# Six-deep buffering of the dense-phase expert tables, with two gather buffers given up and the mask loads moved

A Trainium2 kernel in raw Bass, reviewed for correctness before it was run.

## The reference

~~~python
import math
import jax, jax.numpy as jnp
from jax import lax
import numpy as np
D_MODEL = 1024
BATCH = 1
SEQ = 1024
DEPTH = 1
D_MIX = D_MODEL
D_SSM = D_MIX // 2
SSM_GROUP = 16
N_SSM_GROUPS = D_SSM // SSM_GROUP
SSM_STATE = 64
D_ATTN = D_MIX - D_SSM
N_HEADS = 8
QK_NOPE_DIM = 64
QK_ROPE_DIM = 32
QK_HEAD_DIM = QK_NOPE_DIM + QK_ROPE_DIM
V_HEAD_DIM = D_ATTN // N_HEADS
Q_LORA_RANK = 256
KV_LORA_RANK = 128
ROPE_THETA = 10000.0
Q_BLOCK = 128
D_IN_PROJ = D_SSM + Q_LORA_RANK + KV_LORA_RANK + QK_ROPE_DIM
PEER_HEADS = 8
PEER_N_KEYS = 128
PEER_N_EXPERTS = PEER_N_KEYS * PEER_N_KEYS
PEER_TOPK = 16
PEER_QUERY_DIM = 256
PEER_HALF = PEER_QUERY_DIM // 2
TOKEN_CHUNK = 128
N_ADA = 6
EPS = 1e-6
kernel_name = 'hybrid_s5_mla_peer_block'
def rms_norm(x, gain):
    xf = x.astype(jnp.float32)
    y = xf * lax.rsqrt(jnp.mean(xf * xf, axis=-1, keepdims=True) + EPS)
    return (y * gain.astype(jnp.float32)).astype(x.dtype)
def apply_rope(x, positions):
    half = QK_ROPE_DIM // 2
    inv_freq = ROPE_THETA ** (-jnp.arange(half, dtype=jnp.float32) / half)
    ang = positions.astype(jnp.float32)[:, :, None, None] * inv_freq
    cos, sin = jnp.cos(ang), jnp.sin(ang)
    xf = x.astype(jnp.float32)
    x1, x2 = xf[..., :half], xf[..., half:]
    return jnp.concatenate([x1 * cos - x2 * sin, x2 * cos + x1 * sin], axis=-1).astype(x.dtype)
def _complex_scan_combine(e1, e2):
    a1r, a1i, b1r, b1i = e1
    a2r, a2i, b2r, b2i = e2
    ar = a2r * a1r - a2i * a1i
    ai = a2r * a1i + a2i * a1r
    br = a2r * b1r - a2i * b1i + b2r
    bi = a2r * b1i + a2i * b1r + b2i
    return (ar, ai, br, bi)
def s5_group(u, lam_re, lam_im, log_dt, b_re, b_im, c_re, c_im, d_skip, w_glu, b_glu):
    dtype = u.dtype
    bsz, seq, _ = u.shape
    uf = u.astype(jnp.float32).reshape(bsz, seq, N_SSM_GROUPS, SSM_GROUP)
    lr = lam_re.astype(jnp.float32)
    li = lam_im.astype(jnp.float32)
    dt = jnp.exp(log_dt.astype(jnp.float32))[:, None]
    mag = jnp.exp(lr * dt)
    ar = mag * jnp.cos(li * dt)
    ai = mag * jnp.sin(li * dt)
    den = lr * lr + li * li
    nr, ni = ar - 1.0, ai
    coef_r = ((nr * lr + ni * li) / den)[..., None]
    coef_i = ((ni * lr - nr * li) / den)[..., None]
    br_, bi_ = b_re.astype(jnp.float32), b_im.astype(jnp.float32)
    bbar_r = coef_r * br_ - coef_i * bi_
    bbar_i = coef_r * bi_ + coef_i * br_
    bu_r = jnp.einsum('gpc,bsgc->bsgp', bbar_r, uf)
    bu_i = jnp.einsum('gpc,bsgc->bsgp', bbar_i, uf)
    a_r = jnp.broadcast_to(ar[None, None], (1, seq, N_SSM_GROUPS, SSM_STATE))
    a_i = jnp.broadcast_to(ai[None, None], (1, seq, N_SSM_GROUPS, SSM_STATE))
    _, _, xr, xi = lax.associative_scan(_complex_scan_combine, (a_r, a_i, bu_r, bu_i), axis=1)
    y = (jnp.einsum('gcp,bsgp->bsgc', c_re.astype(jnp.float32), xr)
         - jnp.einsum('gcp,bsgp->bsgc', c_im.astype(jnp.float32), xi)
         + d_skip.astype(jnp.float32) * uf)
    y = jax.nn.gelu(y.reshape(bsz, seq, D_SSM))
    y = y * jax.nn.sigmoid(y @ w_glu.astype(jnp.float32) + b_glu.astype(jnp.float32))
    return y.astype(dtype)
def mla_group(c_q, c_kv, k_rope_raw, positions, q_a_norm, w_uq, kv_a_norm, w_ukv, q_norm, k_norm):
    bsz, seq, _ = c_q.shape
    q = (rms_norm(c_q, q_a_norm) @ w_uq).reshape(bsz, seq, N_HEADS, QK_HEAD_DIM)
    kv = (rms_norm(c_kv, kv_a_norm) @ w_ukv).reshape(bsz, seq, N_HEADS, QK_NOPE_DIM + V_HEAD_DIM)
    k_nope, v = kv[..., :QK_NOPE_DIM], kv[..., QK_NOPE_DIM:]
    k_rope = jnp.broadcast_to(k_rope_raw[:, :, None, :], (bsz, seq, N_HEADS, QK_ROPE_DIM))
    k = jnp.concatenate([k_nope, k_rope], axis=-1)
    q = rms_norm(q, q_norm)
    k = rms_norm(k, k_norm)
    q = jnp.concatenate([q[..., :QK_NOPE_DIM], apply_rope(q[..., QK_NOPE_DIM:], positions)], axis=-1)
    k = jnp.concatenate([k[..., :QK_NOPE_DIM], apply_rope(k[..., QK_NOPE_DIM:], positions)], axis=-1)
    q = q.transpose(0, 2, 1, 3)
    k = k.transpose(0, 2, 1, 3)
    v = v.transpose(0, 2, 1, 3)
    scale = QK_HEAD_DIM ** -0.5
    kpos = jnp.arange(seq)
    def attend_block(i):
        start = i * Q_BLOCK
        qb = lax.dynamic_slice_in_dim(q, start, Q_BLOCK, axis=2)
        s = jnp.einsum('bhqd,bhkd->bhqk', qb, k, preferred_element_type=jnp.float32) * scale
        qpos = start + jnp.arange(Q_BLOCK)
        s = jnp.where(kpos[None, :] <= qpos[:, None], s, -jnp.inf)
        p = jax.nn.softmax(s, axis=-1).astype(v.dtype)
        return jnp.einsum('bhqk,bhkd->bhqd', p, v)
    out = lax.map(attend_block, jnp.arange(seq // Q_BLOCK))
    return out.transpose(1, 0, 3, 2, 4).reshape(bsz, seq, N_HEADS * V_HEAD_DIM)
def peer_ffn(h, w_query, sub_keys, expert_down, expert_up):
    bsz, seq, d = h.shape
    chunks = h.reshape((bsz * seq) // TOKEN_CHUNK, TOKEN_CHUNK, d)
    def chunk_fn(hc):
        q = (hc @ w_query).reshape(TOKEN_CHUNK, PEER_HEADS, 2, PEER_HALF)
        s = jnp.einsum('thpd,pkd->thpk', q, sub_keys, preferred_element_type=jnp.float32)
        s1, i1 = lax.top_k(s[:, :, 0], PEER_TOPK)
        s2, i2 = lax.top_k(s[:, :, 1], PEER_TOPK)
        cand = (s1[..., :, None] + s2[..., None, :]).reshape(TOKEN_CHUNK, PEER_HEADS, PEER_TOPK * PEER_TOPK)
        top_s, top_c = lax.top_k(cand, PEER_TOPK)
        e1 = jnp.take_along_axis(i1, top_c // PEER_TOPK, axis=-1)
        e2 = jnp.take_along_axis(i2, top_c % PEER_TOPK, axis=-1)
        idx = e1 * PEER_N_KEYS + e2
        g = jax.nn.softmax(top_s, axis=-1).astype(hc.dtype)
        u = expert_down[idx]
        a = jax.nn.gelu(jnp.einsum('thkd,td->thk', u, hc))
        return jnp.einsum('thk,thkd->td', g * a, expert_up[idx])
    return lax.map(chunk_fn, chunks).reshape(bsz, seq, d)
def hybrid_layer(x, c, positions, w_ada, b_ada, norm_mix, norm_ffn, w_in,
                 lam_re, lam_im, log_dt, b_re, b_im, c_re, c_im, d_skip, w_glu, b_glu,
                 q_a_norm, w_uq, kv_a_norm, w_ukv, q_norm, k_norm,
                 out_norm_ssm, out_norm_attn, w_out,
                 w_query, sub_keys, expert_down, expert_up):
    mod = (jax.nn.silu(c) @ w_ada + b_ada)[:, None, :]
    shift_m, scale_m, gate_m, shift_f, scale_f, gate_f = jnp.split(mod, N_ADA, axis=-1)
    h = rms_norm(x, norm_mix) * (1.0 + scale_m) + shift_m
    proj = h @ w_in
    u_ssm, c_q, c_kv, k_rope_raw = jnp.split(
        proj, [D_SSM, D_SSM + Q_LORA_RANK, D_SSM + Q_LORA_RANK + KV_LORA_RANK], axis=-1)
    y_ssm = s5_group(u_ssm, lam_re, lam_im, log_dt, b_re, b_im, c_re, c_im, d_skip, w_glu, b_glu)
    y_attn = mla_group(c_q, c_kv, k_rope_raw, positions, q_a_norm, w_uq, kv_a_norm, w_ukv, q_norm, k_norm)
    y = jnp.concatenate([rms_norm(y_ssm, out_norm_ssm), rms_norm(y_attn, out_norm_attn)], axis=-1) @ w_out
    x = x + gate_m * y
    h2 = rms_norm(x, norm_ffn) * (1.0 + scale_f) + shift_f
    return x + gate_f * peer_ffn(h2, w_query, sub_keys, expert_down, expert_up)
def setup_inputs(seed: int = 0) -> dict:
    key = jax.random.key(seed)
    ks = jax.random.split(key, 40)
    L = DEPTH
    def nrm(k, shape, scale):
        return jax.random.normal(k, shape, jnp.float32) * scale
    def gain(k, shape):
        return 1.0 + 0.01 * jax.random.normal(k, shape, jnp.float32)
    G, P, C = N_SSM_GROUPS, SSM_STATE, SSM_GROUP
    n_idx = jnp.arange(P, dtype=jnp.float32)
    lam_im = jnp.broadcast_to(math.pi * n_idx, (L, G, P)) + 0.01 * jax.random.normal(ks[8], (L, G, P), jnp.float32)
    log_dt = jax.random.uniform(ks[9], (L, G), jnp.float32, math.log(1e-3), math.log(1e-1))
    positions = jnp.tile(jnp.arange(SEQ, dtype=jnp.int32)[None, :], (BATCH, 1))
    return {
        'x': nrm(ks[0], (BATCH, SEQ, D_MODEL), 1.0),
        'c': nrm(ks[1], (BATCH, D_MODEL), 1.0),
        'positions': positions,
        'w_ada': nrm(ks[2], (L, D_MODEL, N_ADA * D_MODEL), 0.5 * D_MODEL ** -0.5),
        'b_ada': nrm(ks[3], (L, N_ADA * D_MODEL), 0.01),
        'norm_mix': gain(ks[4], (L, D_MODEL)),
        'norm_ffn': gain(ks[5], (L, D_MODEL)),
        'w_in': nrm(ks[6], (L, D_MODEL, D_IN_PROJ), D_MODEL ** -0.5),
        'lam_re': -0.5 + 0.01 * jax.random.normal(ks[7], (L, G, P), jnp.float32),
        'lam_im': lam_im,
        'log_dt': log_dt,
        'b_re': nrm(ks[10], (L, G, P, C), C ** -0.5),
        'b_im': nrm(ks[11], (L, G, P, C), C ** -0.5),
        'c_re': nrm(ks[12], (L, G, C, P), P ** -0.5),
        'c_im': nrm(ks[13], (L, G, C, P), P ** -0.5),
        'd_skip': nrm(ks[14], (L, G, C), 1.0),
        'w_glu': nrm(ks[15], (L, D_SSM, D_SSM), D_SSM ** -0.5),
        'b_glu': nrm(ks[16], (L, D_SSM), 0.01),
        'q_a_norm': gain(ks[17], (L, Q_LORA_RANK)),
        'w_uq': nrm(ks[18], (L, Q_LORA_RANK, N_HEADS * QK_HEAD_DIM), Q_LORA_RANK ** -0.5),
        'kv_a_norm': gain(ks[19], (L, KV_LORA_RANK)),
        'w_ukv': nrm(ks[20], (L, KV_LORA_RANK, N_HEADS * (QK_NOPE_DIM + V_HEAD_DIM)), KV_LORA_RANK ** -0.5),
        'q_norm': gain(ks[21], (L, QK_HEAD_DIM)),
        'k_norm': gain(ks[22], (L, QK_HEAD_DIM)),
        'out_norm_ssm': gain(ks[23], (L, D_SSM)),
        'out_norm_attn': gain(ks[24], (L, D_ATTN)),
        'w_out': nrm(ks[25], (L, D_MIX, D_MODEL), D_MIX ** -0.5),
        'w_query': nrm(ks[26], (L, D_MODEL, PEER_HEADS * PEER_QUERY_DIM), D_MODEL ** -0.5),
        'sub_keys': nrm(ks[27], (L, 2, PEER_N_KEYS, PEER_HALF), PEER_HALF ** -0.5),
        'expert_down': nrm(ks[28], (L, PEER_N_EXPERTS, D_MODEL), D_MODEL ** -0.5),
        'expert_up': nrm(ks[29], (L, PEER_N_EXPERTS, D_MODEL), 0.5),
    }
def reference(x, c, positions, w_ada, b_ada, norm_mix, norm_ffn, w_in,
              lam_re, lam_im, log_dt, b_re, b_im, c_re, c_im, d_skip, w_glu, b_glu,
              q_a_norm, w_uq, kv_a_norm, w_ukv, q_norm, k_norm,
              out_norm_ssm, out_norm_attn, w_out,
              w_query, sub_keys, expert_down, expert_up):
    for l in range(DEPTH):
        x = hybrid_layer(x, c, positions, w_ada[l], b_ada[l], norm_mix[l], norm_ffn[l], w_in[l],
                         lam_re[l], lam_im[l], log_dt[l], b_re[l], b_im[l], c_re[l], c_im[l],
                         d_skip[l], w_glu[l], b_glu[l],
                         q_a_norm[l], w_uq[l], kv_a_norm[l], w_ukv[l], q_norm[l], k_norm[l],
                         out_norm_ssm[l], out_norm_attn[l], w_out[l],
                         w_query[l], sub_keys[l], expert_down[l], expert_up[l])
    return x
_drawn_inputs = setup_inputs
def setup_inputs(seed=0):
    import zlib
    import numpy as np
    out = dict(_drawn_inputs(seed))
    spreads = {}
    factors = {'b_ada': 3.497,
     'norm_mix': 8.0,
     'norm_ffn': 20.707,
     'lam_re': 64.0,
     'b_glu': 29.241,
     'q_a_norm': 8.0,
     'kv_a_norm': 8.0,
     'q_norm': 8.0,
     'k_norm': 8.0,
     'out_norm_ssm': 38.778,
     'out_norm_attn': 37.497}
    for name, (base, spread) in spreads.items():
        noise = np.random.default_rng([zlib.crc32(name.encode()), seed]).standard_normal(out[name].shape)
        drawn = base * np.exp(spread * noise) if base else spread * noise
        out[name] = __import__('jax').numpy.asarray(drawn.astype(out[name].dtype))
    for name, factor in factors.items():
        out[name] = (out[name] * factor).astype(out[name].dtype)
    return out
~~~

## The kernel before

This version passed the check below.

Parts that the change does not touch are left out, as marked.

~~~python
import math
from contextlib import ExitStack
import numpy as np
import concourse.bass as bass
from concourse import mybir
FP32 = mybir.dt.float32
U32 = mybir.dt.uint32
I32 = mybir.dt.int32
ALU = mybir.AluOpType
ACT = mybir.ActivationFunctionType
AX = mybir.AxisListType
P = 128
D = 1024
KD = D // P
SEQ = 1024
NT = SEQ // P
DS = 512
KS = DS // P
G, NP, C = 32, 64, 16
T2 = G // 2
L = P // C
NC = SEQ // L
H = 8
DN, DR, DV = 64, 32, 64
DQK = DN + DR
HALF = DR // 2
QL, KL = 256, 128
DPROJ = DS + QL + KL + DR
PH, PK, TOPK = 8, 128, 16
EPS = 1e-6
TWO_PI = 2 * math.pi
# ... lines 32 to 34 left out
ROUND = 1.5 * 2 ** 23
PI_LOW = 3.1415925
BIG = 24704
KB = 1024
V_C, V_NM, V_NF, V_BA, V_QA, V_KVA, V_OS, V_OA, V_BG, V_END = 0, 8, 16, 24, 72, 74, 75, 79, 83, 87
SHIFT_M, SCALE_M, GATE_M, SHIFT_F, SCALE_F, GATE_F = 0, 8, 16, 24, 32, 40
# ... lines 41 to 51 left out
class Store:
    def __init__(self, nc):
        self.own = {n: Chain(None, nc.alloc_semaphore(name=f"own_{n}")) for n in ("dve", "pool")}
    def chain(self, eng, name):
        self.own[name].eng = eng
        return self.own[name]
def place(nc, name, shape, kb, dt=FP32):
    return nc.alloc_sbuf_tensor_at(name, shape, dt, offset=BIG + int(kb * KB))
def banks(ctx, nc, name, n):
    return [ctx.enter_context(nc.psum_tensor(f"{name}{i}", [P, 512], FP32)) for i in range(n)]
# ... lines 62 to 72 left out
def phase_ab(nc, A, S):
    ctx = ExitStack()
    S.ident = nc.alloc_sbuf_tensor("ident", [P, P], FP32)
    S.cols = nc.alloc_sbuf_tensor("cols", [P, V_END + 3 * T2], FP32)
    S.vec = S.cols[:, 0:V_END]
    S.mod = nc.alloc_sbuf_tensor("mod", [P, 48], FP32)
    S.a_m = nc.alloc_sbuf_tensor("a_m", [P, KD], FP32)
    S.a_f = nc.alloc_sbuf_tensor("a_f", [P, KD], FP32)
    S.rope = nc.alloc_sbuf_tensor("rope", [P, 2, NT, HALF], FP32)
    S.gqk = nc.alloc_sbuf_tensor("gqk", [P, 2, DQK], FP32)
    S.gcol = nc.alloc_sbuf_tensor("gcol", [DQK, 2], FP32)
    S.eps = nc.alloc_sbuf_tensor("eps", [P, 1], FP32)
    S.ssa = nc.alloc_sbuf_tensor("ssa", [P, NT], FP32)
# ... lines 86 to 93 left out
    MW = DPROJ - DS
# ... lines 95 to 111 left out
    NR = len(wada)
# ... lines 113 to 117 left out
    small = lambda *a: ctx.enter_context(nc.sbuf_tensor(*a))
# ... lines 119 to 131 left out
    r_kept = nc.dram_tensor("r_kept", (SEQ,), FP32, kind="Internal").ap()
    PIECES = ((0, 1), (1, 3), (3, 5), (5, 8))
    PIECE_OF = [n for n, (first, end) in enumerate(PIECES) for _ in range(first, end)]
# ... lines 135 to 139 left out
    ROWS = [SCALE_M + k for k in range(KD)] + [SHIFT_M + k for k in range(KD)]
    WIDE = 4
    with ctx:
# ... lines 143 to 147 left out
        def sem(n):
            S.first_sems.append(nc.alloc_semaphore(name=n))
# ... lines 150 to 169 left out
        def _(sp):
# ... lines 171 to 174 left out
            def row_load(n):
                if n >= NR:
                    sp.wait_ge(w_used, n - NR + 1)
                sp.dma_start(wada[n % NR][:], w[ROWS[n]]).then_inc(w_in[n % NR], 16)
            for n, (first, end) in enumerate(PIECES):
                row_load(first)
# ... lines 181 to 398 left out
        def _(dve):
            v = nc.vector
            ch = S.chain(dve, "dve")
            def weigh_row(n):
                dve.wait_ge(w_in[n % NR], 16 * (n // NR + 1))
                wb = wada[n % NR][:]
                b = ROWS[n]
# ... lines 406 to 576 left out
def phase_c(nc, A, S):
    TQ = 4
    W = TQ * NC
    S.yst = place(nc, "yst", [P, NT, KS, P], 183)
    S.ss = nc.alloc_sbuf_tensor("ss_s5", [P, NT], FP32)
# ... lines 582 to 596 left out
    FIRST_ROW, ROWS = GATE_M, 28
    NW = len(wrow)
    S.heads_in = nc.alloc_semaphore(name="heads_in")
    S.rows_ssm_keys_in, S.yst_out = (nc.alloc_semaphore(name=n) for n in ("rows_ssm_keys_in", "yst_out"))
    with ExitStack() as ctx:
        ones = ctx.enter_context(nc.sbuf_tensor("ones_c", [P, 1], FP32))
        r0, r1, i0, i1, y0, y1, t0, t1 = banks(ctx, nc, "pcc", 8)
        sem = lambda n: ctx.enter_context(nc.semaphore(n))
# ... lines 605 to 610 left out
        GLU_BANK = (r0, r1, i0, i1, y0, y1, r0, r1)
# ... lines 612 to 626 left out
        def _(pe):
# ... lines 628 to 654 left out
            def square_sums(b):
# ... lines 656 to 658 left out
                for n in range(4):
                    i = 4 * (b % 2) + n
                    last = t.matmul(t0[:, i:i + 1], squares[:, b % 2, n * P:(n + 1) * P], ones[:], start=b == 0 and n == 0,
                                    stop=b >= 6, skip_group_check=True)
                last.then_inc(sq_summed, 1)
# ... lines 664 to 830 left out
def phase_d(nc, A, S):
# ... lines 832 to 843 left out
    HQ = 5
    FIRST = 2
    S.sk = place(nc, "sk", [P, 2, PK], 180)
    S.wout_ssm = place(nc, "wout_ssm", [P, KS, D], 104)
    S.by_head = nc.alloc_sbuf_tensor("by_head", [P, NT * H], FP32)
    S.silu_late = place(nc, "silu_late", [P, D], 80)
    S.LATE = 4
    S.yst_kept = nc.dram_tensor("yst_kept", (P, NT - FIRST, KS, P), FP32, kind="Internal").ap()
    with ExitStack() as ctx:
        root_first = ctx.enter_context(nc.sbuf_tensor("root_first", [P, 1], FP32))
        kss = ctx.enter_context(nc.sbuf_tensor("kss", [P, NT], FP32))
        ss = ctx.enter_context(nc.sbuf_tensor("ss", [P, NT, H], FP32))
        q0, q1, k0, k1, tq0, tq1, tk0, tk1 = banks(ctx, nc, "pdd", 8)
        sem = lambda n: ctx.enter_context(nc.semaphore(n))
# ... lines 858 to 916 left out
        def _(act):
# ... lines 918 to 920 left out
            for it in range(NT + 1):
                i = it
                if i < NT:
# ... lines 924 to 930 left out
                    if i >= 1:
                        act.wait_ge(summed, 2 * i)
                    for n, bank in enumerate((k0, k1)):
                        kv = bank[:].rearrange("p (h n) -> p h n", h=4)
                        last = s.activation(sq[:, H * DQK + n * 4 * DN:H * DQK + (n + 1) * 4 * DN].rearrange("p (h n) -> p h n", h=4),
                                            kv[:, :, 0:DN], ACT.Square)
                    for n, bank in enumerate((k0, k1)):
                        kv = bank[:].rearrange("p (h n) -> p h n", h=4)
                        last = s.activation(S.v[:, i, n * 256:(n + 1) * 256].rearrange("p (h n) -> p h n", h=4), kv[:, :, DN:], ACT.Copy)
                    last.then_inc(squared, 1)
                i = it - 1
                if 0 <= i:
                    for n, bank in enumerate((tq0, tq1)):
                        act.wait_ge(tq_done, 2 * i + n + 1)
                        s.activation(S.qt[:, i, 4 * n:4 * n + 4, :], bank[0:DQK, :].rearrange("p (h n) -> p h n", h=4),
# ... lines 946 to 953 left out
        def _(dve):
            v = nc.vector
            own = S.chain(dve, "dve")
            for n in range(2):
                g1 = bcast(S.gqk[:, n, DN:DN + HALF], 1, [P, NT, HALF])
                g2 = bcast(S.gqk[:, n, DN + HALF:], 1, [P, NT, HALF])
                for m, (g, fn) in enumerate(((g1, 1), (g2, 0), (g2, 1), (g1, 0))):
                    own.mark(v.tensor_tensor(tab[:, n, m], S.rope[:, fn], g, ALU.mult))
            own.mark(v.tensor_tensor(ksq[:], S.kr[:], S.kr[:], ALU.mult))
            own.wait()
            own.mark(v.tensor_reduce(kss[:], ksq[:], AX.X, ALU.add))
            x1, x2 = S.kr[:, :, 0:HALF], S.kr[:, :, HALF:]
            for m, x in enumerate((x1, x2, x2, x1)):
                own.mark(v.tensor_tensor(rk[:, m], x, tab[:, 1, m], ALU.mult))
            own.wait()
# ... lines 969 to 972 left out
            for it in range(NT + 1):
# ... lines 974 to 987 left out
                if 0 <= i:
                    for n, bank in enumerate((tk0, tk1)):
                        dve.wait_ge(tk_done, 2 * i + n + 1)
                        v.tensor_scalar(S.kt[:, 4 * n:4 * n + 4, tile(i)], bank[0:DQK, :].rearrange("p (h n) -> p h n", h=4),
                                        S.gcol[:, 1:2], None, ALU.mult).then_inc(k_out, 1)
                i = it
                if i < NT:
                    dve.wait_ge(std, i + 1)
                    own.step(v.reciprocal(ss[:, i], ss[:, i]))
                    if i >= 2:
                        dve.wait_ge(tk_done, 2 * (i - 1))
                    for n, bank in enumerate((k0, k1)):
                        v.tensor_tensor(kf[:, i % 2, 4 * n:4 * n + 4, 0:DN], bank[:].rearrange("p (h n) -> p h n", h=4)[:, :, 0:DN],
                                        bcast(ss[:, i, 4 * n:4 * n + 4], 2, [P, 4, DN]), ALU.mult).then_inc(k_scaled, 1)
# ... lines 1002 to 1005 left out
        def _(pool):
# ... lines 1007 to 1009 left out
            for i in range(NT):
# ... lines 1011 to 1013 left out
                x1, x2 = qs[:, i % 2, :, DN:DN + HALF], qs[:, i % 2, :, DN + HALF:]
                for m, x in enumerate((x1, x2, x2, x1)):
                    own.mark(p.tensor_tensor(rt[:, m], x, bcast(tab[:, 0, m, i, :], 1, [P, H, HALF]), ALU.mult))
                own.wait()
# ... lines 1018 to 1022 left out
def phase_ef(nc, A, S):
    FIRST, R, NA, PARTS = 2, 8, 16, 6
    LOWEST = -3.0e38
    OLD = 6
    SLOTS = OLD * P
    ON_PE = 540
    PARTLY = ON_PE // P
    DT = NT - OLD
    DENSE_TASK = OLD * PH
    CHUNKS = PK
    TASKS = NT * PH
    items = [(i, h) for i in range(NT) for h in range(H)]
    EARLY = FIRST * H
    yat = place(nc, "yat", [P, NT, 2, KS, P], 0)
    h2 = place(nc, "h2", [P, NT, D], 0)
    wout_att = place(nc, "wout_att", [P, KS, D], 88)
    wout_b = place(nc, "wout_b", [P, KD, D], 32)
    rows_of = [place(nc, "rows_a", [P, 3, D], 120), place(nc, "rows_b", [P, 3, D], 64)]
    part_a = [place(nc, "part_a0", [P, D], 132), place(nc, "part_a1", [P, D], 168)]
    part_b = place(nc, "part_b", [P, D], 76)
    x2_at = {i: place(nc, f"x2_{i}", [P, D], kb) for i, kb in ((0, 187), (1, 183), (2, 168), (3, 172), (5, 187), (6, 152), (7, 160))}
    pair = [place(nc, f"pair{r}", [P, 2 * D], kb)[:] for r, kb in enumerate((80, 191, 104, 112, 88, 96, 120, 128))]
    pex = [place(nc, f"pex{n}", [P, SEQ], kb) for n, kb in enumerate((136, 160, 164))]
    pts = place(nc, "pts", [P, SEQ], 140)
    ya = place(nc, "ya", [P, DS], 144)
# ... lines 1048 to 1058 left out
    qt_one = place(nc, "qt_one", [P, 2, P], 182)
    wq = [place(nc, f"wq{n}", [P, 4, KD, PK], kb) for n, kb in enumerate((136, 32, 48, 64))]
    lists = place(nc, "lists", [P, DT, 3, P], 4)
    lists_t = place(nc, "lists_t", [P, DT, 3, P], 8)
    staged_a = place(nc, "staged_a", [P, 4, 2, PK], 183)
    staged_b = place(nc, "staged_b", [P, 14, 2, PK], 136)
    hot1 = place(nc, "hot1", [P, 2, 4, PK], 64)
    hot2 = place(nc, "hot2", [P, 2, 4, PK], 68)
    HALF_T = P // 2
    w_half = [place(nc, f"w_half{n}", [P, PK, HALF_T], kb) for n, kb in enumerate((32, 80))]
    best_e = place(nc, "best_e", [P, 4, TOPK], 199)
    iota_row = place(nc, "iota_row", [P, PK], 199.25)
    down_c = [place(nc, f"down_c{n}", [P, KD, PK], 32 + 4 * n) for n in range(4)]
    up_c = [place(nc, f"up_c{n}", [P, D], 48 + 4 * n) for n in range(4)]
    w_c = [place(nc, f"w_c{n}", [P, 2 * DT, 4, HALF_T], 64 + 4 * n) for n in range(2)]
    zc = [place(nc, f"zc{n}", [P, DT * P], 72 + n) for n in range(8)]
    acc_at = {4: place(nc, "acc_4", [P, D], 168), 5: place(nc, "acc_5", [P, D], 172)}
    gate_row = place(nc, "gate_row", [P, D], 164)
    w_kept = nc.dram_tensor("w_kept", (2 * DT, PK, PK, HALF_T), FP32, kind="Internal").ap()
    late_rows = [place(nc, f"late_row{n}", [P, D], kb) for n, kb in enumerate((84, 160, 191, 195))]
    LATE_AT = 6 * KD - S.LATE
    row_cols = (S.mod[:, GATE_M:GATE_M + KD], S.a_f[:], S.mod[:, SHIFT_F:SHIFT_F + KD])
    yst_kept = S.yst_kept
    GROUPS = [(0,)] + [(h, PH + h) for h in range(1, PH)] + [(PH,)] + [(2 * PH,), (2 * PH + 1,)]
    dense_task = lambda j: DENSE_TASK + PH * (j % DT) + j // DT
    LATER = [(24, 25), (32, 33), (26, 27), (40, 41), (28, 29), (34, 35), (30, 31), (42, 43), (36, 37), (44, 45), (38, 39), (46, 47)]
    LATER_AT = [(344, 349)] + [(343 + 16 * k, 348 + 16 * k) for k in range(1, 11)] + [(513, 518)]
    LATE_ASKS = sorted([(254 + 16 * j, 18 + j) for j in range(6)] + [(259 + 16 * j if j < 6 else 258 + 16 * j, dense_task(j)) for j in range(16)]
                       + [(at, t) for pair_, slots in zip(LATER, LATER_AT) for at, t in zip(slots, pair_)])
    GROUPS += [(t,) for _, t in LATE_ASKS]
    LATE_ASKED = {t: at for at, t in LATE_ASKS}
    GROUP_OF = {t: q for q, group in enumerate(GROUPS) for t in group}
    ASKED_AT = [5, 13, 24, 32, 43, 52, 61, 215, 228]
    FOUND_AT = [15, 22, 35, 41, 54, 62, 77, 98, 108, 121, 136, 153, 165, 176, 222, 234]
    DENSE_FOUND = {dense_task(j): 266 + 16 * j for j in range(DT * PH)}
# ... lines 1094 to 1109 left out
    FOUND_ORDER = sorted(range(TASKS), key=lambda t: (found_at(t), t))
    FOUND_POS = {t: n for n, t in enumerate(FOUND_ORDER)}
    SCORES_AT, STAGED_BEFORE, row_user = {}, {}, {}
    by_turns = list(range(PH)) + [2 * PH, 2 * PH + 1] + [t for _, t in LATE_ASKS if t < 3 * PH or t >= DENSE_TASK]
    in_b = [t for p_ in LATER for t in p_ if t >= 34 or t >= 40]
    for n, t in enumerate(by_turns):
        SCORES_AT[t] = (0, PH + n % 2)
    for t in range(PH, 2 * PH):
# ... lines 1118 to 1120 left out
    SCORES_AT[32], SCORES_AT[33] = (1, 2), (1, 3)
    for n, t in enumerate(in_b):
        SCORES_AT[t] = (2, n)
    for t in [t for group in GROUPS for t in group]:
# ... lines 1125 to 1127 left out
    ASKED = {asked_at(group[0]): q for q, group in enumerate(GROUPS) if asked_at(group[0]) >= 0 and q >= 2}
    AHEAD, TURN_1 = 2, 1
    WIDE = lambda q: len(GROUPS[q]) - 1
    QUERIED = {n + 2 + 2 * WIDE(q): q for n, q in ASKED.items()} | {TURN_1 + 2: 1}
    SCORED = {n + 3 + 2 * WIDE(q): q for n, q in ASKED.items()} | {TURN_1 + 3: 1}
    STAGED = {n + (1 if q >= 2 else 0): q for n, q in SCORED.items()}
    STRIDE = lambda t: [1, 1, 1, 2, 1, 2, 2, 1, 2, 2, 2, 2, 2, 1, 2, 2][t - 2] if 2 <= t < 2 * PH + 2 else 1
    FOUND = {found_at(t) + m * STRIDE(t): (t, m) for t in range(1, TASKS) for m in range(PARTS)}
    TURNED = {asked_at(2 * PH) - 4: 2, 256: 6, 262: 7} | {TURN_1: 1}
    TURNED |= {LATER_AT[k][0] - (4 if k < 11 else 3): LATER[k][0] // PH for k in range(12)}
    TURNS = [(-1, 0)] + sorted(TURNED.items())
    TURN_NO = {n: m for m, (n, i) in enumerate(TURNS)}
    ASKING = {}
    for n, i in TURNS:
        if 2 <= i < OLD:
            users = [q for q, group in enumerate(GROUPS) if 2 * PH <= group[0] < DENSE_TASK and asked_at(group[0]) < n]
            ASKING[n] = max(users) + 1 if users else GROUP_OF[2 * PH - 1] + 1
    BATCHES = [(t,) for t in range(PH)] + sorted([(t, t + 1) for t in range(PH, DENSE_TASK, 2)] + [(DENSE_TASK + h, DENSE_TASK + PH + h) for h in range(PH)],
                                                 key=lambda b: found_at(b[-1]))
    LAST_DENSE = max(b for b, tasks in enumerate(BATCHES) if tasks[0] >= DENSE_TASK)
# ... lines 1148 to 1151 left out
    STEP = {m: PAIR[m] + 0.5 * {2: 7.25, 3: 7.25, 4: 5.0, 5: 6.8, 6: 7.7, 7: 8.3}[items[m][0]] for m in PAIR}
    AT_SCORES = {int(k): m + o for m, n in PAIR.items() for k, o in ((n, 0), (STEP[m], 1))}
    AT_TOP = {n + 3: m for n, m in AT_SCORES.items()}
    AT_EXP = {int(STEP[m]) + 3: (m, m + 1) for m in PAIR}
    AT_TURN = {int(k) + 4: m + o for m, n in PAIR.items() for k, o in ((STEP[m], 0), (2 * STEP[m] - n, 1))}
    AT_TURNED = {n + 3: m for n, m in AT_TURN.items()}
    AT_VALUES = {n + 3: m for n, m in AT_TURN.items()}
    WEIGHED, taken = {}, 0
    for b, tasks in enumerate(BATCHES):
        if b >= 1:
            found = max(found_at(tasks[-1]) + (PARTS - 1) * STRIDE(tasks[-1]) + 1, taken + 1)
            taken = min((n for n in AT_EXP if found <= n <= found + 8), default=found)
            WEIGHED[taken] = b
    LAST = {items[m][0]: n for n, m in AT_VALUES.items() if items[m][1] == H - 1}
    AT_NORMAL = {n + 3: i for i, n in LAST.items()}
    AT_SQUARE = {n + 4: i for i, n in LAST.items()}
    AT_BACK = {n + 3: i for i, n in LAST.items()}
    ROW_AT = {LAST[NT - 1] + 1 + r: 3 + r for r in range(3)}
    PROJECT = {192 + 10 * (i - FIRST): i for i in range(FIRST, NT)}
    ACC = (0, 0, 0, 1, 0, 1, 0, 1)
    END = {P * (i + 1) + (1 if i < 2 else 8): i for i in range(PARTLY)}
    LISTED = {v: k for k, v in WEIGHED.items()}[LAST_DENSE] + 4
    GATE_ROW_AT = 525
    GROUPS_W, HALF_G = DT * P // 4, P // 8
    FIRST_MASK = 524
    MASKED = {FIRST_MASK + m // 4: range(m - m % 4, m - m % 4 + 4) for m in range(GROUPS_W)}
    START = ON_PE + 2
    CHUNK_AT = {}
    for c in range(CHUNKS):
        CHUNK_AT.setdefault(START + int(c * (SLOTS - START) / CHUNKS), []).append(c)
    LAST_SLOT = SLOTS + 2
    BUF, turn_of, count_of, BEFORE, COUNT = [], {}, {}, [], []
    FOR_W = (0, 4, 5, 2)
    for n in range(SLOTS):
        among = [r for r in range(R) if r not in FOR_W] if FIRST_MASK <= n < START else range(R)
        r = min(among, key=lambda k: turn_of.get(k, k - R))
        BUF.append(r)
        BEFORE.append(turn_of.get(r, -1))
        turn_of[r] = n
        count_of[r] = count_of.get(r, 0) + 1
        COUNT.append(count_of[r])
    LAST_FOR_W = max(n for n in range(FIRST_MASK) if BUF[n] in FOR_W)
    with ExitStack() as ctx:
        small = lambda *a: ctx.enter_context(nc.sbuf_tensor(*a))
        top = small("top", [P, NT * H], FP32)
        rsum = S.by_head
        top_v = small("top_v", [P, 2, TOPK], FP32)
# ... lines 1199 to 1215 left out
        pa = ctx.enter_context(nc.psum_tensor("acc_a", [P, D], FP32))
        pb = ctx.enter_context(nc.psum_tensor("acc_b", [P, D], FP32))
        tt = ctx.enter_context(nc.psum_tensor("turns", [P, D], FP32))
        accs = (pa, pb)
        ob, qs = banks(ctx, nc, "pef", 2)
        sem = lambda n: ctx.enter_context(nc.semaphore(n))
# ... lines 1222 to 1226 left out
        rs_std, rs_ready, h2_ready = sem("f_std"), sem("f_rs"), sem("f_h2")
        a_done, b_done, a_out, b_read, x2_ready, std2_ready, rs2_ready = sem("f_ad"), sem("f_bd"), sem("f_ao"), sem("f_br"), sem("f_x2"), sem("f_std2"), sem("f_rs2")
        piece_in = [sem(f"g_piece{n}") for n in range(2)]
        wq_in = [sem(f"g_wq{n}") for n in range(4)]
        pair_in = [sem(f"g_pair{n}") for n in range(R)]
        dotted, up_used, w_ready, ga_ready, scaled = sem("g_dot"), sem("g_upused"), sem("g_w"), sem("g_ga"), sem("g_sc")
        less_ready, exp_ready, idx_ready, g_ready = sem("g_less"), sem("g_exp"), sem("g_idx"), sem("g_gate")
        t_done, q_done, q_out, s_done, s_out, s_read = (sem(f"g_{n}") for n in ("t", "q", "qo", "s", "so", "sr"))
        acc_read, fin_ready, stored, back_done = (sem(f"g_{n}") for n in ("acc", "fin", "st", "back"))
        summed, lists_turned, gate_row_done = (sem(f"h_{n}") for n in ("sum", "lt", "grd"))
        hot1_ready, hot2_ready, hot2_scaled, w_done, w_out = (sem(f"h_{n}") for n in ("h1", "h2", "h2s", "wd", "wo"))
        w_stored = [sem(f"h_ws{n}") for n in range(2)]
        down_in, up_in, w_in = [sem(f"h_dn{n}") for n in range(4)], [sem(f"h_up{n}") for n in range(4)], [sem(f"h_wi{n}") for n in range(2)]
        first_done, gelu_out, z_ready, second_done, dense_part = (sem(f"h_{n}") for n in ("fd", "go", "z", "sd", "dp"))
        part_added, tile_done = sem("h_pa"), sem("h_td")
        block = ctx.enter_context(nc.Block())
        tile = lambda i: slice(i * P, (i + 1) * P)
        half = lambda buf, m: buf[:, (m % 2) * 512:(m % 2) * 512 + 512] if items[m][0] < 4 else buf[:]
        probs = lambda m: pex[0][:, (m % 2) * 512:(m % 2) * 512 + 512] if items[m][0] < 4 else pex[m % 3][:]
        x2_of = lambda i: x2_at[i][:] if i in x2_at else h2[:, 0, :]
        rows = lambda i, r: rows_of[i >= FIRST][:, r]
        part = lambda i: part_a[i][:] if i < FIRST else part_b[:]
        TT_COUNT = {}
        def gates_of(batch):
            first = BATCHES[batch][0]
# ... lines 1252 to 1255 left out
        first_bank = lambda c: (pb, tt)[c % 4 // 2][:, (c % 2) * 512:(c % 2) * 512 + DT * P]
        second_bank = lambda j, n: (pa[:, n * 512:(n + 1) * 512] if j == 0 else (ob, qs)[n][:])
        def hold(eng, s, value):
            eng.wait_ge(s, value)
            eng.nop(nofuse=True)
        @block.sync
        def _(sp):
# ... lines 1263 to 1288 left out
            sp.wait_ge(fin_ready, 1)
            sp.dma_start(out[0], h2[:, 0, :]).then_inc(stored, 16)
            x_load(5)
            sp.wait_ge(at_done, len(items))
# ... lines 1293 to 1306 left out
            sp.wait_ge(h2_ready, NT)
            sp.dma_start(wq[3][:], wc[3]).then_inc(wq_in[3], 16)
            for i in range(1, PARTLY):
                sp.wait_ge(fin_ready, i + 1)
                sp.dma_start(out[i], h2[:, i, :]).then_inc(stored, 16)
            def w_store(m):
                sp.wait_ge(w_out, HALF_G * (m + 1))
                sp.dma_start(w_kept[m].rearrange("p c t -> p (c t)"), w_half[m % 2][:].rearrange("p c t -> p (c t)")).then_inc(w_stored[m % 2], 16)
            down = A["down_t"]
            up = A["up_t"]
            kept = w_kept.rearrange("h p (b c) t -> b p h (c t)", c=4)
            def down_load(c):
                if c >= 4:
                    sp.wait_ge(first_done, c - 3)
                sp.dma_start(down_c[c % 4][:].rearrange("p k n -> p (k n)"), down[c]).then_inc(down_in[c % 4], 16)
            def up_load(c):
                if c >= 4:
                    sp.wait_ge(second_done, c - 3)
                sp.dma_start(up_c[c % 4][:], up[c]).then_inc(up_in[c % 4], 16)
            def mask_load(b):
                if b >= 2:
                    sp.wait_ge(z_ready, 4 * (b - 1))
                sp.dma_start(w_c[b % 2][:].rearrange("p h c t -> p h (c t)"), kept[b]).then_inc(w_in[b % 2], 16)
            for m in range(3):
                w_store(m)
            sp.wait_ge(w_stored[0], 32)
            for c in range(4):
                down_load(c)
            w_store(3)
            for c in range(4):
                up_load(c)
            sp.wait_ge(w_stored[1], 32)
            for b in range(2):
                mask_load(b)
            for c in range(4, CHUNKS + 2):
                if c < CHUNKS:
                    down_load(c)
                if c >= 6:
                    up_load(c - 2)
                if c % 4 == 0 and 8 <= c < CHUNKS:
                    mask_load(c // 4)
            for i in range(PARTLY, OLD):
                sp.wait_ge(fin_ready, i + 1)
                sp.dma_start(out[i], acc_at[i][:]).then_inc(stored, 16)
            for i in range(OLD, NT):
                sp.wait_ge(fin_ready, i + 1)
                sp.dma_start(out[i], h2[:, i, :]).then_inc(stored, 16)
            sp.wait_ge(stored, 16 * NT)
        @block.gpsimd
        def _(pool):
            p = nc.gpsimd
            own = S.chain(pool, "pool")
# ... lines 1359 to 1378 left out
            for n in range(SLOTS):
# ... lines 1380 to 1394 left out
                if k == 0:
                    hold(pool, idx_ready, t + 1)
                if n >= START and BUF[n] in FOR_W and BEFORE[n] < START:
                    hold(pool, w_stored[1], 32)
                if 0 <= BEFORE[n] < ON_PE:
# ... lines 1400 to 1405 left out
        def _(pe):
# ... lines 1407 to 1428 left out
            def at_scores(m):
# ... lines 1430 to 1437 left out
                for b in range(0, (i + 1) * P, 512):
                    end = min(b + 512, (i + 1) * P)
                    diagonal = end == (i + 1) * P
                    if diagonal:
                        t.matmul(sc[:, i * P:end], S.ident[:], mask[:], start=True, stop=False, skip_group_check=True)
                    last = t.matmul(sc[:, b:end], S.qt[:, i, h, :], S.kt[:, h, b:end], start=not diagonal, stop=True, skip_group_check=True)
                last.then_inc(at_done, 1)
            def at_turn(m):
# ... lines 1446 to 1453 left out
            def at_values(m):
                i, h = items[m]
                pe.wait_ge(tt_out, pts_out[m])
                if h == 0 and i >= 1:
                    pe.wait_ge(ya_ready, i)
                for b in range(i + 1):
# ... lines 1460 to 1508 left out
            def turn(i):
                pe.wait_ge(h2_ready, i + 1)
                turns_free()
                for k in range(KD):
                    last = t.transpose(tt[:, k * P:(k + 1) * P], h2[:, i, k * P:(k + 1) * P], S.ident[:])
                last.then_inc(t_done, 1)
                evicted["act"] += 1
                turned_out[i] = evicted["act"]
            def queries(q, parts=(0, 1)):
# ... lines 1518 to 1528 left out
                for n in parts:
# ... lines 1530 to 1535 left out
                    for k in range(KD):
                        asking = h2t[:, :, k, :] if WIDE(q) else h2[:, to, k * P:(k + 1) * P] if to >= OLD else h2t[:, min(to, 1), k, :]
                        last = t.matmul(view(qs[:, n * wide:(n + 1) * wide]), weight[:, k, :], asking,
                                        start=k == 0, stop=k == KD - 1)
# ... lines 1540 to 1548 left out
            def add_up(n):
                i = n // P
                if n == 0:
                    pe.wait_ge(b_read, FIRST)
                elif n % P == 0 and i < 3:
                    pe.wait_ge(acc_read, i)
                elif n == 3 * P:
# ... lines 1556 to 1559 left out
                for k in range(KD):
                    last = t.matmul(accs[ACC[i]][:, k * P:(k + 1) * P], pair[BUF[n]][:, D + k * P:D + (k + 1) * P], S.ident[:],
                                    is_transpose=True, start=n % P == 0 and k % 4 == 0, stop=n % P == P - 1 or n == ON_PE - 1,
                                    skip_group_check=True)
                last.then_inc(up_used, 1)
# ... lines 1565 to 1591 left out
                for k in range(4):
                    last = t.matmul(pb[:, (m % 2) * 512 + k * PK:(m % 2) * 512 + (k + 1) * PK], hot1[:, m % 2, k, :], hot2[:, m % 2, k, :],
                                    start=True, stop=True)
                last.then_inc(w_done, 1)
            def gate_to_row():
                turns_free()
                for k in range(KD):
                    last = t.transpose(tt[:, k * P:(k + 1) * P], S.mod[:, GATE_F + k:GATE_F + k + 1].to_broadcast([P, P]), S.ident[:])
                last.then_inc(gate_row_done, 1)
                evicted["act"] += 1
                TT_COUNT["gate"] = evicted["act"]
            def first_product(c):
                pe.wait_ge(down_in[c % 4], 16 * (c // 4 + 1))
                if c == 0:
                    pe.wait_ge(w_out, GROUPS_W)
                if c == 2:
                    turn_back(PARTLY)
                    turns_free()
                if c >= 4:
                    pe.wait_ge(gelu_out, c - 3)
                o = first_bank(c).rearrange("p (m n) -> p m n", n=P)
                for k in range(KD):
                    last = t.matmul(o, down_c[c % 4][:, k, :], h2[:, OLD:, k * P:(k + 1) * P], start=k == 0, stop=k == KD - 1)
                last.then_inc(first_done, 1)
            def second_product(c):
                if c == 0:
                    pe.wait_ge(s_out, len(GROUPS))
                    pe.wait_ge(ya_ready, NT)
                    pe.wait_ge(acc_read, PARTLY + 1)
                pe.wait_ge(z_ready, c + 1)
                pe.wait_ge(up_in[c % 4], 16 * (c // 4 + 1))
                for j in range(DT):
                    for n in range(2):
                        last = t.matmul(second_bank(j, n), zc[c % 8][:, j * P:(j + 1) * P], up_c[c % 4][:, n * 512:(n + 1) * 512],
                                        start=c == 0, stop=c == CHUNKS - 1, skip_group_check=True)
                    if c == CHUNKS - 1 and j < DT - 1:
                        last.then_inc(tile_done, 1)
                last.then_inc(second_done, 1)
            def head_step(m):
                if m + 1 < EARLY:
                    at_scores(m + 1)
                if m % H:
                    at_values(m - 1)
                at_turn(m)
            def keep_busy(n):
                for _ in range(n):
# ... lines 1638 to 1670 left out
            project_att(1)
            for n in range(START):
                if n in AT_SCORES:
                    at_scores(AT_SCORES[n])
# ... lines 1675 to 1691 left out
                if n in ASKED:
                    queries(ASKED[n], (0,) if WIDE(ASKED[n]) else (0, 1))
                if n - 2 in ASKED and WIDE(ASKED[n - 2]):
                    queries(ASKED[n - 2], (1,))
                if n in SCORED:
# ... lines 1697 to 1705 left out
                if n < ON_PE:
                    add_up(n)
            for c in range(CHUNKS + 2):
                if c < CHUNKS:
                    first_product(c)
                if c >= 2:
                    second_product(c - 2)
        @block.scalar
        def _(act):
# ... lines 1715 to 1735 left out
            def square(i):
                act.wait_ge(x2_ready, i + 1)
                s_.activation(part(i) if i < FIRST else h2[:, i], x2_of(i), ACT.Square, scale=D ** -0.5,
                              accum_out=ss2[:, i:i + 1]).then_inc(std2_ready, 1)
            def turned(n):
                i = TURNS[TURN_NO[n]][1]
                act.wait_ge(t_done, TURN_NO[n] + 1)
                if n in ASKING:
                    act.wait_ge(q_done, ASKING[n])
                to = h2[:, i, :] if i >= OLD else h2t[:, min(i, 1)].rearrange("p k n -> p (k n)")
                s_.activation(to, tt[:], ACT.Copy).then_inc(tt_out, 1)
            def queried(q):
# ... lines 1748 to 1753 left out
            def scored(q):
                act.wait_ge(s_done, q + 1)
                for m, task in enumerate(GROUPS[q]):
                    if STAGED_BEFORE[task] >= 0:
                        act.wait_ge(s_read, FOUND_POS[STAGED_BEFORE[task]] + 1)
# ... lines 1759 to 1790 left out
            def dense_gelu(c):
                act.wait_ge(first_done, c + 1)
                if c >= 8:
                    act.wait_ge(second_done, c - 7)
                s_.activation(zc[c % 8][:], first_bank(c), ACT.Gelu_apprx_tanh).then_inc(gelu_out, 1)
            def gelu(n):
                k = (n // TOPK) % (2 * PH)
# ... lines 1798 to 1826 left out
            for n in range(SLOTS):
                if n % TOPK == 0:
                    need = 1 + max(b for b, tasks in enumerate(BATCHES) if tasks[0] <= n // TOPK)
                    if need > ready:
                        act.wait_ge(g_ready, need)
# ... lines 1832 to 1854 left out
                for m in MASKED.get(n, ()):
                    masks_scaled(m)
                    if m >= 2:
                        masks_out(m - 2)
                if n - 1 in MASKED and n not in MASKED:
                    masks_out(GROUPS_W - 2)
                    masks_out(GROUPS_W - 1)
# ... lines 1862 to 1866 left out
        def _(dve):
# ... lines 1868 to 1932 left out
            def make_early_h2(i):
                dve.wait_ge(x2_ready, i + 1)
                own.step(v.tensor_tensor(h2[:, i], x2_of(i), rows(i, 1), ALU.mult))
                dve.wait_ge(rs2_ready, i + 1)
                v.scalar_tensor_tensor(h2[:, i], h2[:, i], rs[:, 2, i:i + 1], rows(i, 2), ALU.mult, ALU.add).then_inc(h2_ready, 1)
            def add_x(i):
                dve.wait_ge(x_in[i], 16)
                v.tensor_tensor(x2_of(i), x2_of(i), part(i), ALU.add).then_inc(x2_ready, 1)
            def make_h2(i):
                dve.wait_ge(rs2_ready, i + 1)
                own.step(v.scalar_tensor_tensor(h2[:, i], x2_of(i), rs[:, 2, i:i + 1], rows(i, 1), ALU.mult, ALU.mult))
            def shift_h2(i):
                v.tensor_tensor(h2[:, i], h2[:, i], rows(i, 2), ALU.add).then_inc(h2_ready, 1)
            c = cand[:].rearrange("p a b -> p (a b)")
            def find_half(task, n):
# ... lines 1948 to 1983 left out
            def find_experts(task):
# ... lines 1985 to 1987 left out
                if task >= DENSE_TASK:
                    j, h = task // PH - OLD, task % PH
                    if task == DENSE_TASK:
                        dve.wait_ge(stored, 32)
# ... lines 1992 to 2038 left out
            def add_row(n):
                i, at_ = n // P, n % P
                dve.wait_ge(w_ready, n + 1)
                if n > ON_PE:
                    dve.wait_ge(summed, n - ON_PE)
                acc, up, weight = acc_at[i][:], pair[BUF[n]][:, D:], w[:, n % NA:n % NA + 1]
                if at_ == 0 or n == ON_PE:
                    v.tensor_scalar(acc, up, weight, None, ALU.mult).then_inc(summed, 1)
                else:
                    v.scalar_tensor_tensor(acc, up, weight, acc, ALU.mult, ALU.add).then_inc(summed, 1)
            def close_summed(i):
                dve.wait_ge(summed, P * (i + 1) - ON_PE)
# ... lines 2051 to 2055 left out
            def mask_product(c):
                dve.wait_ge(gelu_out, c + 1)
                if c % 4 == 0:
                    dve.wait_ge(w_in[(c // 4) % 2], 16 * (c // 8 + 1))
                z = zc[c % 8][:].rearrange("p (h t) -> p h t", t=HALF_T)
                v.tensor_tensor(z, z, w_c[(c // 4) % 2][:, :, c % 4, :], ALU.mult).then_inc(z_ready, 1)
            def dense_close(j):
                if j < DT - 1:
                    dve.wait_ge(tile_done, j + 1)
                else:
                    dve.wait_ge(second_done, CHUNKS)
                to = h2[:, OLD + j, :]
                for n in range(2):
                    half_ = slice(n * 512, (n + 1) * 512)
                    v.tensor_tensor(to[:, half_], second_bank(j, n), gate_row[:, half_], ALU.mult).then_inc(dense_part, 1)
                dve.wait_ge(dense_part, 2 * (j + 1))
                v.tensor_tensor(to, to, x2_of(OLD + j), ALU.add).then_inc(fin_ready, 1)
            def dot(n):
                dve.wait_ge(pair_in[BUF[n]], 16 * COUNT[n])
# ... lines 2075 to 2083 left out
            def close(i):
                dve.wait_ge(back_done, i + 1)
                v.tensor_tensor(h2[:, i, :], tt[:], x2_of(i), ALU.add).then_inc(fin_ready, 1)
            def finish_part():
                dve.wait_ge(up_used, ON_PE)
# ... lines 2089 to 2187 left out
INS = ['x', 'x_t', 'c', 'cols', 'pos_cols', 'w_ada_t', 'w_in', 's5_cb', 'd_cols', 'gain_cols',
       'w_glu', 'w_uq', 'w_ukv', 'q_norm', 'k_norm', 'w_out', 'w_query_t', 'sub_keys', 'experts', 'down_t', 'up_t']
def program(nc, A):
    S = Store(nc)
# ... lines 2192 to 2214 left out
def kernel(**inputs):
# ... lines 2216 to 2220 left out
    for name in INS:
        a = np.ascontiguousarray(laid[name])
        arrays[f"in_{name}_dram"] = a
        A[name] = nc.dram_tensor(f"in_{name}_dram", a.shape, mybir.dt.from_np(a.dtype), kind="ExternalInput").ap()
    A["out"] = nc.dram_tensor("out_0_dram", (1, SEQ, D), FP32, kind="ExternalOutput").ap()
# ... lines 2226 to 2229 left out
~~~

## The change

The dense phase streams 128 chunks of the down and up tables through SBUF while the per-token gathers of the other tiles continue. The change deepens each table ring from four buffers to six, so that table loads run further ahead of the PE. The extra 16 KB comes from gather buffers 0 and 4, which the slots from `START` on no longer use. The SP queue issues each mask load two steps later, to stay in step with the deeper down ring.

~~~diff
--- before.py
+++ after.py
@@ -1067,10 +1067,11 @@
     HALF_T = P // 2
     w_half = [place(nc, f"w_half{n}", [P, PK, HALF_T], kb) for n, kb in enumerate((32, 80))]
     best_e = place(nc, "best_e", [P, 4, TOPK], 199)
     iota_row = place(nc, "iota_row", [P, PK], 199.25)
-    down_c = [place(nc, f"down_c{n}", [P, KD, PK], 32 + 4 * n) for n in range(4)]
-    up_c = [place(nc, f"up_c{n}", [P, D], 48 + 4 * n) for n in range(4)]
+    TABLES = 6
+    down_c = [place(nc, f"down_c{n}", [P, KD, PK], kb) for n, kb in enumerate((32, 36, 40, 44, 80, 84))]
+    up_c = [place(nc, f"up_c{n}", [P, D], kb) for n, kb in enumerate((48, 52, 56, 60, 88, 92))]
     w_c = [place(nc, f"w_c{n}", [P, 2 * DT, 4, HALF_T], 64 + 4 * n) for n in range(2)]
     zc = [place(nc, f"zc{n}", [P, DT * P], 72 + n) for n in range(8)]
     acc_at = {4: place(nc, "acc_4", [P, D], 168), 5: place(nc, "acc_5", [P, D], 172)}
     gate_row = place(nc, "gate_row", [P, D], 164)
@@ -1181,10 +1182,11 @@
         CHUNK_AT.setdefault(START + int(c * (SLOTS - START) / CHUNKS), []).append(c)
     LAST_SLOT = SLOTS + 2
     BUF, turn_of, count_of, BEFORE, COUNT = [], {}, {}, [], []
     FOR_W = (0, 4, 5, 2)
+    FOR_TABLES = (0, 4)
     for n in range(SLOTS):
-        among = [r for r in range(R) if r not in FOR_W] if FIRST_MASK <= n < START else range(R)
+        among = [r for r in range(R) if r not in FOR_W] if FIRST_MASK <= n < START else range(R) if n < START else [r for r in range(R) if r not in FOR_TABLES]
         r = min(among, key=lambda k: turn_of.get(k, k - R))
         BUF.append(r)
         BEFORE.append(turn_of.get(r, -1))
         turn_of[r] = n
@@ -1235,9 +1237,9 @@
         acc_read, fin_ready, stored, back_done = (sem(f"g_{n}") for n in ("acc", "fin", "st", "back"))
         summed, lists_turned, gate_row_done = (sem(f"h_{n}") for n in ("sum", "lt", "grd"))
         hot1_ready, hot2_ready, hot2_scaled, w_done, w_out = (sem(f"h_{n}") for n in ("h1", "h2", "h2s", "wd", "wo"))
         w_stored = [sem(f"h_ws{n}") for n in range(2)]
-        down_in, up_in, w_in = [sem(f"h_dn{n}") for n in range(4)], [sem(f"h_up{n}") for n in range(4)], [sem(f"h_wi{n}") for n in range(2)]
+        down_in, up_in, w_in = [sem(f"h_dn{n}") for n in range(TABLES)], [sem(f"h_up{n}") for n in range(TABLES)], [sem(f"h_wi{n}") for n in range(2)]
         first_done, gelu_out, z_ready, second_done, dense_part = (sem(f"h_{n}") for n in ("fd", "go", "z", "sd", "dp"))
         part_added, tile_done = sem("h_pa"), sem("h_td")
         block = ctx.enter_context(nc.Block())
         tile = lambda i: slice(i * P, (i + 1) * P)
@@ -1315,15 +1317,15 @@
             down = A["down_t"]
             up = A["up_t"]
             kept = w_kept.rearrange("h p (b c) t -> b p h (c t)", c=4)
             def down_load(c):
-                if c >= 4:
-                    sp.wait_ge(first_done, c - 3)
-                sp.dma_start(down_c[c % 4][:].rearrange("p k n -> p (k n)"), down[c]).then_inc(down_in[c % 4], 16)
+                if c >= TABLES:
+                    sp.wait_ge(first_done, c - TABLES + 1)
+                sp.dma_start(down_c[c % TABLES][:].rearrange("p k n -> p (k n)"), down[c]).then_inc(down_in[c % TABLES], 16)
             def up_load(c):
-                if c >= 4:
-                    sp.wait_ge(second_done, c - 3)
-                sp.dma_start(up_c[c % 4][:], up[c]).then_inc(up_in[c % 4], 16)
+                if c >= TABLES:
+                    sp.wait_ge(second_done, c - TABLES + 1)
+                sp.dma_start(up_c[c % TABLES][:], up[c]).then_inc(up_in[c % TABLES], 16)
             def mask_load(b):
                 if b >= 2:
                     sp.wait_ge(z_ready, 4 * (b - 1))
                 sp.dma_start(w_c[b % 2][:].rearrange("p h c t -> p h (c t)"), kept[b]).then_inc(w_in[b % 2], 16)
@@ -1342,9 +1344,9 @@
                 if c < CHUNKS:
                     down_load(c)
                 if c >= 6:
                     up_load(c - 2)
-                if c % 4 == 0 and 8 <= c < CHUNKS:
+                if c % 4 == 2 and 10 <= c < CHUNKS + 2:
                     mask_load(c // 4)
             for i in range(PARTLY, OLD):
                 sp.wait_ge(fin_ready, i + 1)
                 sp.dma_start(out[i], acc_at[i][:]).then_inc(stored, 16)
@@ -1600,9 +1602,9 @@
                 last.then_inc(gate_row_done, 1)
                 evicted["act"] += 1
                 TT_COUNT["gate"] = evicted["act"]
             def first_product(c):
-                pe.wait_ge(down_in[c % 4], 16 * (c // 4 + 1))
+                pe.wait_ge(down_in[c % TABLES], 16 * (c // TABLES + 1))
                 if c == 0:
                     pe.wait_ge(w_out, GROUPS_W)
                 if c == 2:
                     turn_back(PARTLY)
@@ -1610,20 +1612,20 @@
                 if c >= 4:
                     pe.wait_ge(gelu_out, c - 3)
                 o = first_bank(c).rearrange("p (m n) -> p m n", n=P)
                 for k in range(KD):
-                    last = t.matmul(o, down_c[c % 4][:, k, :], h2[:, OLD:, k * P:(k + 1) * P], start=k == 0, stop=k == KD - 1)
+                    last = t.matmul(o, down_c[c % TABLES][:, k, :], h2[:, OLD:, k * P:(k + 1) * P], start=k == 0, stop=k == KD - 1)
                 last.then_inc(first_done, 1)
             def second_product(c):
                 if c == 0:
                     pe.wait_ge(s_out, len(GROUPS))
                     pe.wait_ge(ya_ready, NT)
                     pe.wait_ge(acc_read, PARTLY + 1)
                 pe.wait_ge(z_ready, c + 1)
-                pe.wait_ge(up_in[c % 4], 16 * (c // 4 + 1))
+                pe.wait_ge(up_in[c % TABLES], 16 * (c // TABLES + 1))
                 for j in range(DT):
                     for n in range(2):
-                        last = t.matmul(second_bank(j, n), zc[c % 8][:, j * P:(j + 1) * P], up_c[c % 4][:, n * 512:(n + 1) * 512],
+                        last = t.matmul(second_bank(j, n), zc[c % 8][:, j * P:(j + 1) * P], up_c[c % TABLES][:, n * 512:(n + 1) * 512],
                                         start=c == 0, stop=c == CHUNKS - 1, skip_group_check=True)
                     if c == CHUNKS - 1 and j < DT - 1:
                         last.then_inc(tile_done, 1)
                 last.then_inc(second_done, 1)
~~~

## The check

The check is the build for the chip, then a run in the instruction-level simulator with its race detector on. The run must end, and the outputs must be finite and agree with the reference within bounds. The ways it can end:

A. it passes
B. a data race: two accesses to the same memory (SBUF, PSUM or DRAM) that nothing orders, a PSUM bank conflict among them
C. a semaphore race: a wait that different increments can meet, or an increment or clear that is not ordered with a wait and can change what the wait sees
D. deadlock or hang: instructions wait on each other for ever, whether the build finds the cycle, the simulator stops, or the run times out
E. NaN or inf turns up in an output or on the way
F. wrong values: finite, but they differ from the reference by more than the check allows
G. a read of memory that was never written or still holds another tile's data, or an access out of bounds
H. the build refuses the kernel: no space, an operand or instruction that the hardware rules do not allow, or a check of the builder such as low-precision accumulation
I. the chip stops the program with an error

## The review, before the run

**New addresses (least trusted place).** `down_c[4]` and `down_c[5]` sit at 80 and 84 KB, and `up_c[4]` and `up_c[5]` at 88 and 92, each 4 KB. That range is `pair[0]` (80–88) plus `pair[4]` (88–96), and it lies inside `w_half[1]` (80–112).
- `zc` ends at 80 and `pair[5]` starts at 96, so neither overlaps.
- `wout_att`, `silu_late` and `late_rows[0]` share the range but belong to earlier work, before the gathers and `w_half[1]` reuse it.

**Gathers against tables.**
- For `n >= START` the choice excludes `FOR_TABLES = (0, 4)`. For slots 524 to 541 it excludes all of `FOR_W`.
- So buffers 0 and 4 are last gathered before 524. The existing `w_half[1]` writes already had to follow those uses.
- The conditional expression parses as intended, and `BUF` below `START` is unchanged.

**`w_half[1]` against tables.** `down_load(4)` and `down_load(5)` have lost their `first_done` wait. They come after `sp.wait_ge(w_stored[1], 32)` on the same engine. That value needs both odd stores complete, so the last read of `w_half[1]` is over. `up_load(4)` is issued later still, at loop value 6. The first four of each ring stay inside `w_half[0]` (32–64), after `sp.wait_ge(w_stored[0], 32)`.

**Ring reuse.**
- `down_load(c)` waits for `first_done` at `c - 5`, which means products 0 to `c - 6` are done. Chunk `c - 6` is the previous owner of the buffer.
- `up_load(c)` does the same with `second_done`.
- The reader waits for `16 * (c // TABLES + 1)` on a semaphore per buffer. The previous load was consumed before the next is issued, so two loads never share a count.
- All indices in both products use `% TABLES`. The remaining `% 4` belongs to PSUM banks and masks, and the `% 8` to `zc`.

**Mask loads.**
- The condition `c % 4 == 2 and 10 <= c < CHUNKS + 2` gives c = 10, 14, …, 126, hence b = 2 to 31, with none missing and none twice.
- `z_ready >= 4 * (b - 1)` covers the last chunk of block b−2, the earlier owner of `w_c[b % 2]`.

**Deadlock.**
- At SP step 4b+2 the waits are `first_done >= 4b-3`, `second_done >= 4b-5` and `z_ready >= 4b-4`.
- DVE can block on mask b only in `mask_product(4b)`, after `gelu_out >= 4b+1`. By then PE has finished `first_product(4b)`.
- `second_product(4b-6)` precedes it in PE order, and the z values needed are earlier in DVE order. Every wait is therefore already met.
- Up loads reach chunk 127 at c = 129 and down loads reach it at c = 127.

**Six gather buffers.**
- Slots 542 and 543 take buffers 5 and 2 and still hold for `w_stored[1]`. Slots 544 to 547 take the buffers of 538 to 541. From 548 on, `BEFORE[n] = n - 6`.
- `LAST_SLOT = SLOTS + 2` suggests that `add_row` trails `dot` by about two slots. Six is enough, since slots 524 to 541 already run on four.
- `COUNT` and `BEFORE` are derived from `BUF`, so `pair_in` waits follow. The bodies of `dot` and of the pool's summed wait are not shown. The old schedule was already irregular, so a fixed distance of eight is unlikely there.

**Build and numerics.** There are four more semaphores. The visible ones are well under the 256 that the Trainium skill's main page, "Trainium Kernel Development and Optimization", gives for a NeuronCore, though the total is not shown. Arithmetic, order of accumulation and PSUM use are unchanged.

A 89%, B 4%, C 1%, D 3%, E 0.5%, F 1%, G 0.5%, H 1%, I 0%.

Forecast: A

## The result

The version passed the check. It also gave the right result on a Trainium2 chip.

## Which parts matter

Each of these was run through the same check:

- the change without its part at lines 1239 to 1325 (from `down_in, up_in, w_in = [sem(f"h_dn{n}") for n in range(4)], [sem(f"h_u`) of the kernel before: was refused by the build ("IndexError: list index out of range /   line 2195, in program: phase(nc, A, S) /   line 1407, in phase_ef: @block.tensor")
- the change without its part at lines 1604 to 1604 (from `pe.wait_ge(down_in[c % 4], 16 * (c // 4 + 1))`) of the kernel before: deadlocked ("DeadlockException: Deadlock detected! / simulate(): machine quiescent with 5 timeline(s) still parked — deadlock: /   core 0 I-15715: parked on SemWait { wait: SyncWait { sync_type: semaphore, id: 216, ant_name: Some("h_dn0"), wait_mode: sem_ge_imm, wait_value: Some(64), wait_reg: None }, receive_overhead_ns: 12 }")
- the change without its part at lines 1614 to 1625 (from `last = t.matmul(o, down_c[c % 4][:, k, :], h2[:, OLD:, k * P:(k + 1) *`) of the kernel before: failed with a data race ("RaceCondition: Single-core race (core 0) / READ(down_c0_2610) without proper synchronization with prior op WRITE(down_c0_2610) that updates h_dn0 to 32, but this READ only waited on h_dn0 >= 16. The prior op is SDMA packets on HWDGE queue of SP (qSPDynamicHW) engines 0,1,2,3,4,5,6,7,8,9,10,11,12,13,14,15 (#126 on engine 0). / Prior Instruction I-2728 :  SP DMACopy wait:S[h_fd]>=1 out=[dt.float32@down_c0_2610_set:[[1024, 128], [1, 1024]]] in=[dt.float32@in_down_t_dram_set+786432:[[1024, 128], [1, 1024]]] queue=qSPDynamicHW mode=Copy oob_is_err=True cce_op")

## Why

**The six-deep rings.** Chunk c lands in buffer `c % TABLES`.
- `sp.wait_ge(first_done, c - TABLES + 1)` holds a reload until products 0 to c − 6 are finished. Product c − 6 is the last reader of that buffer.
- `pe.wait_ge(down_in[c % TABLES], 16 * (c // TABLES + 1))` then holds the reader for its own load. The up ring does the same with `second_done`.
- The depth appears in the semaphore lists, the loader's index and wait, the reader's wait, and the matmul operand. The lists, the indices and the reader's wait must agree, and the runs with a part left out show this for three groups of these places.

**Semaphore lists and loaders left at four.** The tensor block indexes past the lists, and the build stops with `IndexError: list index out of range`.

**The down wait left at four.** `first_product(12)` then asks `h_dn0` for 16 * (12 // 4 + 1) = 64. Under the six-deep loader, chunks 0, 6, 12 and 18 raise that semaphore, so 64 needs chunk 18.
- In SP order, `down_load(18)` stands behind `first_done >= 13`, and only product 12 can supply the thirteenth increment.
- PE waits at product 12 for chunk 18, and SP waits before chunk 18 for product 12. The report shows `wait_value: Some(64)` on `h_dn0`.
- Products 4 to 11 ask for chunks that SP can still issue, so the stop comes only at the thirteenth product.

**The operands and the up wait left at four.** The reported write starts at element 786432 = 6 × 131072, which is chunk 6, and waits only for `h_fd` to reach 1.
- Product 4 would read `down_c[0]` after waiting on `h_dn4`. Its last wait on `h_dn0` was 16, in product 0.
- This matches "this READ only waited on h_dn0 >= 16". The message does not name the product; the count does, since the write's wait on `h_fd` already puts product 0 before it.

**The reused SBUF.** The new buffers fill 80 to 96 KB, inside `w_half[1]` and over `pair[0]` and `pair[4]`.
- The initial loops still load only four chunks. Chunk 4 of either table follows `sp.wait_ge(w_stored[1], 32)` on SP, so both stores out of `w_half[1]` have finished. Widening the first loop to `TABLES` would put `down_load(4)` ahead of that wait, over a buffer still to be stored (not run).
- Counting the schedule, buffer 4 is last gathered at slot 516 and buffer 0 at 520. `FOR_TABLES` keeps both out from slot 542. Without it, a gather on the Pool queue and a table load on SP could write the same bytes with nothing shown to order them (not run).

**Mask loads.** At step 4b + 2 the preceding loads wait for `first_done >= 4b - 3` and `second_done >= 4b - 5`. Those are the same values that the old step 4b had with depth four. The move keeps each mask load at the same point of progress. Leaving it at 4b was not run.

**What is not settled.** No run isolates the placements, the `FOR_TABLES` exclusion or the mask step, and none isolates the up ring alone. The writers of `w_half[1]` and the Pool's full waits lie in lines left out. For these, the only runs are those of the whole version.

## On a chip

The result states that this version also gave the right output on a Trainium2 chip, so the remaining doubt is timing that one good run need not exercise. The Trainium skill's page "DMA: Bandwidth & Descriptors" says that two loads in flight on one semaphore can satisfy a wait early and leave stale data; the table rings avoid this with one semaphore per buffer and a reload only after the previous load was used.

## The review in hindsight

The forecast was right. The deciding steps were checking that all indices in both products use `% TABLES`, and matching each reload wait to the product that last read the buffer. The left-out-part runs failed at stale lists, indices and a reader's wait, by build error, deadlock and race; none isolates a reload wait. Placing the fifth and sixth loads after `w_stored[1]` settled their order against the stores out of `w_half[1]`.

Two points were thinner. "a fixed distance of eight is unlikely there" rests on plausibility about lines left out, and the pass rather than the review supports it. The deadlock paragraph argued that the new mask step cannot deadlock, but did not compare it with the old one. That comparison shows unchanged thresholds and so explains the shift by two.

## What to carry to other kernels

When a ring's depth changes, list every place that carries it: buffer list, semaphore list, loader index, reuse wait, reader's wait and reader's operand. A stale reader's wait here ended in a deadlock only at the thirteenth chunk, and a stale operand in a race, so count several turns of the ring with real semaphore values. Give each in-flight buffer its own semaphore, as the Trainium skill's page "DMA: Bandwidth & Descriptors" advises.
